# A change to a kernel

A Trainium2 kernel in raw Bass. Each change is traced through the code before it is run; then its result is given, and at the end why.

## The inputs

From the reference program:

~~~python
D_MODEL = 1024
BATCH = 1
SEQ = 256
DEPTH = 2
HEAD_DIM = 64
RET_HEADS = 4
FOX_HEADS = 4
RWKV_HEADS = 4
RET_W = RET_HEADS * HEAD_DIM
FOX_W = FOX_HEADS * HEAD_DIM
RWKV_W = RWKV_HEADS * HEAD_DIM
RET_CHUNK = 128
FOX_BLOCK = 128
ROPE_BASE = 10000.0
DECAY_LORA = 64
AAA_LORA = 64
GATE_LORA = 128
N_BRANCH = 3
D_FF = -(-(8 * D_MODEL) // (3 * 256)) * 256
NORM_EPS = 1e-6
RET_GN_EPS = 1e-5
RWKV_GN_EPS = 64e-5
RET_COLS = 4 * RET_W
FOX_COLS = 3 * FOX_W + FOX_HEADS
RWKV_COLS = 3 * RWKV_W + DECAY_LORA + AAA_LORA + GATE_LORA
GATE_COLS = N_BRANCH * D_MODEL
IN_COLS = RET_COLS + FOX_COLS + RWKV_COLS + GATE_COLS
GRID_W = 64
NQ_A = 4
NKV_A = 2
NQ_B = 4
NKV_B = 2
NH_C = 4
NQ_D = 4
NKV_D = 2
DIFF_DIM = HEAD_DIM // 2
BRANCH_W = 4 * HEAD_DIM
D_MIX = 4 * BRANCH_W
D_IN = (2 * NQ_A + 2 * NKV_A) * HEAD_DIM + (2 * NQ_B + 2 * NKV_B) * HEAD_DIM + 4 * NH_C * HEAD_DIM + (2 * NQ_D + 2 * NKV_D) * 2 * DIFF_DIM
Q_BLOCK = 128
WINDOW = 128
NA_KH = 8
NA_KW = 16
EPS = 1e-6
def setup_inputs(seed=0):
    out = dict(first_inputs(seed))
    for name, value in second_inputs(seed + 1).items():
        if name != "x":
            out[name + "_2"] = value
    return out
def setup_inputs(seed=0):
    import zlib
    import numpy as np
    out = dict(_drawn_inputs(seed))
    spreads = {}
    factors = {'ret_gn': 5.982,
     'fox_q_norm': 8.0,
     'fox_k_norm': 8.0,
     'rwkv_k_k': 8.0,
     'rwkv_k_a': 5.208,
     'rwkv_gn': 5.814,
     'norm_g_2': 6.055,
     'qn_a_2': 8.0,
     'kn_a_2': 8.0,
     'sink_b_2': 8.0,
     'rpb_c_2': 8.0,
     'lam_k1_2': 2.983,
     'lam_q2_2': 6.989,
     'lam_k2_2': 8.0,
     'subln_d_2': 8.0,
     'final_g_2': 2.783}
    for name, (base, spread) in spreads.items():
        noise = np.random.default_rng([zlib.crc32(name.encode()), seed]).standard_normal(out[name].shape)
        drawn = base * np.exp(spread * noise) if base else spread * noise
        out[name] = __import__('jax').numpy.asarray(drawn.astype(out[name].dtype))
    for name, factor in factors.items():
        out[name] = (out[name] * factor).astype(out[name].dtype)
    return out
~~~

## The kernel

This version passes the check below. Parts that the changes do not touch are left out, as marked.

~~~python
from contextlib import ExitStack
import numpy as np
import concourse.bass as bass
from concourse import mybir
F32 = mybir.dt.float32
F32R = mybir.dt.float32r
ALU = mybir.AluOpType
ACT = mybir.ActivationFunctionType
AX = mybir.AxisListType
P = 128
D = 1024
KT = D // P
S = 256
NT = S // P
DEPTH = 2
HD = 64
NH = 4
W4 = NH * HD
# ... lines 19 to 22 left out
CHUNK = 64
LEVELS = 6
RING = 6
# ... lines 26 to 49 left out
def constant_tables():
# ... lines 51 to 59 left out
    same = (j // CHUNK == i[None] // CHUNK)
    mid = j % CHUNK < CHUNK // 2
# ... lines 62 to 74 stand in the diff
        inv = (np.float32(10000.0) ** (-np.arange(n_half, dtype=np.float32) / np.float32(n_half))).astype(np.float32)
        ang = positions[:, None].astype(np.float32) * inv[None]
        c, s = np.cos(ang), np.sin(ang)
        return np.concatenate([c, c], 1), np.concatenate([-s, s], 1)
    def both(c, s, name):
# ... lines 80 to 100 left out
BRANCHES = [1, 0, 2]
# ... lines 102 to 114 left out
def put(ap, at, n):
    dims = [list(d) for d in ap.ap]
    dims.insert(at, [0, n])
    return bass.AP(tensor=ap.tensor, offset=ap.offset, ap=dims)
class Signal:
    def __init__(self, ctx, nc, name, per, step=1, credit=0):
        self.sem = ctx.enter_context(nc.semaphore(name)) if isinstance(name, str) else name
        self.per, self.step, self.credit = per, step, credit
    def after(self, layer, k):
        return self.sem, layer * (self.per * self.step) + (k + self.credit) * self.step
# ... lines 125 to 127 left out
def build(nc, x_in, w_in, w_fox, lora_w, p_all, w_out, w_gate_up, w_down, cols, vec1, mu, w_in2, w_out2,
          vec2, rpb, tables, out):
    with ExitStack() as ctx:
        def sb(name, shape):
            return ctx.enter_context(nc.sbuf_tensor(name, shape, F32))
        def sig(name, per, step=1, credit=0):
            return Signal(ctx, nc, name, per, step, credit)
        bank = [ctx.enter_context(nc.psum_tensor(f"bank{b}", [P, 512], F32)) for b in range(8)]
# ... lines 136 to 141 left out
        ring = sb("ring", [P, RING, 2048])
# ... lines 143 to 149 left out
        scratch = sb("scratch", [P, 14336])
        small = sb("small", [P, 512])
        tab, at = {}, 0
# ... lines 153 to 155 left out
        ident = tab["ident"]
# ... lines 157 to 162 left out
        gate = arena[:, 0:6144].rearrange("p (m s) -> p m s", m=24)
        rw = arena[:, 6144:8192].rearrange("p (t c) -> p t c", t=NT)
        z2 = arena[:, 0:NT * D_IN2].rearrange("p (t c) -> p t c", t=NT)
        def carve(base, *widths):
            got = []
            for w in widths:
                got.append(scratch[:, base:base + w])
                base += w
            return got
# ... lines 172 to 174 left out
        root = sb("root", [P, S])
# ... lines 176 to 182 left out
        in_high = [nc.alloc_sbuf_tensor_at(f"in_high{i}", [P, KT, 256], F32R, offset=ring_at + 8192 * (4 + i)) for i in range(2)]
        in_third = nc.alloc_sbuf_tensor_at("in_third", [P, KT, 256], F32R, offset=scratch_at + 4 * 2560)
        high2 = [(*in_high, in_third), (in_high[0], in_third, in_high[1])]
        in_low = [nc.alloc_sbuf_tensor_at(f"in_low{i}", [P, KT, 256], F32R, offset=ring_at + 8192 * i) for i in range(4)]
# ... lines 187 to 207 left out
        ring_in = [sig(f"ring_in{s}", U1[s], 16) for s in range(RING)]
# ... lines 209 to 217 left out
        in_hi = sig("in_high_done", 23)
        in_hi2 = goes_on(in_hi, G2)
        in_lo = sig("in_low_done", 23)
# ... lines 221 to 243 left out
        y_T = sig("y_T", 3)
# ... lines 245 to 279 left out
        rw_fc = sig("rw_fcopy", 1)
        rw_fd = sig("rw_fadd", 1)
        rw_fe = sig("rw_fexp", 1)
        rw_ep = sig("rw_ep", 1)
# ... lines 284 to 294 stand in the diff
        rt_q = sig("rt_q", 10)
        rt_qc = sig("rt_qc", 10)
        rt_ak = sig("rt_ak", 2)
# ... lines 298 to 313 stand in the diff
        mg = sig("merge_full", 12)
# ... lines 315 to 317 left out
        gt_n = sig("gates_scaled", 3)
# ... lines 319 to 350 left out
        passed = sig("passed", 0)
# ... lines 352 to 362 left out
        a_s = carve(10752, 1024)[0].rearrange("p (b c) -> p b c", b=2)
# ... lines 364 to 397 stand in the diff
        bias_raw = carve(4608, 2048)[0].rearrange("p (t h r c) -> p t h r c", t=NT, h=NH, r=4)
# ... lines 399 to 480 left out
        def _(pe):
# ... lines 482 to 512 left out
            def group(l, g):
                pe.wait_ge(*in_lo.after(l, g + 1))
                if g >= 4 and g % 2 == 0:
                    pe.wait_ge(*g_out.after(l, g - 2))
                for t in range(NT):
                    if g < PAIRED1:
                        last = half_pair(g, t, 2 * l)
                    else:
                        last = token_major(split_operands(g), bank[g % 4][:, t * 256:(t + 1) * 256], t)
                last.then_inc(g_full.sem, 1)
# ... lines 523 to 660 left out
            def rw_decay_sums(l):
                pe.wait_ge(*rw_lw.after(l, 1))
                for t in range(NT):
# ... lines 664 to 768 stand in the diff
                pe.wait_ge(*y_T.after(l, b + 1))
                s = SLOT1[23 + i]
                pe.wait_ge(*ring_in[s].after(l, SLOT1[:23 + i].count(s) + 1))
                w = ring[:, s, :].rearrange("p (k n) -> p k n", k=2)
# ... lines 773 to 1087 left out
        def _(act):
# ... lines 1089 to 1107 left out
            def in_split2(l, n):
                act.wait_ge(*ring_in2[n % 4].after(l, n // 4 + 1))
                f(high2[l][n % 3][:], ring[:, n % 4, :].rearrange("p (k n) -> p k n", k=KT), ACT.Copy).then_inc(in_hi2.sem, 1)
            def in_split(l, n, slots, done):
                act.wait_ge(*slots[n % 4].after(l, n // 4 + 1))
                f(in_high[n % 2][:], ring[:, n % 4, :].rearrange("p (k n) -> p k n", k=KT), ACT.Copy).then_inc(done.sem, 1)
# ... lines 1114 to 1120 stand in the diff
                if g == 0:
                    sums(2 * l)
                if g == 1:
                    act.wait_ge(*norms.root.after(2 * l, 1))
                b = bank[g % 4][:].rearrange("p (t c) -> p t c", t=2)
                if g < PAIRED1:
                    if g % 2:
                        to = rw[:, :, (g - 1) * 256:(g + 1) * 256] if g < 4 else rf[:, :, (g - 5) * 256:(g - 3) * 256]
                        for t in range(NT):
                            last = f(to[:, t], bank[(g - 1 + t) % 4][:], ACT.Copy, scale=rstd_x[:, t:t + 1])
                        last.then_inc(g_out.sem, 2)
                elif g < 11:
                    scaled(rf[:, :, (g - 4) * 256:(g - 3) * 256], b, rstd_x).then_inc(g_out.sem, 1)
# ... lines 1134 to 1140 stand in the diff
            def gate_tanh(l, i):
                act.wait_ge(*gt_n.after(l, i + 1))
                g_ = gate[:, 16 - 8 * i:24 - 8 * i, :]
                f(g_, g_, ACT.Tanh, scale=0.5).then_inc(gt.sem, 1)
            def y_copy(l, b, tp_s, to, from_bank, done, scale=1.0):
                act.wait_ge(*tp_s.after(l, b + 1))
                f(to, from_bank[:].rearrange("p (c s) -> p c s", c=2), ACT.Copy, scale=scale).then_inc(done.sem, 1)
# ... lines 1148 to 1171 left out
            for l in range(DEPTH):
# ... lines 1173 to 1191 left out
                f(w_g, bank[4][:], ACT.Copy).then_inc(rl_g.sem, 1)
# ... lines 1193 to 1195 left out
                f(w_ep, bank[5][:], ACT.Exp)
# ... lines 1197 to 1205 stand in the diff
                        act.wait_ge(*ret_tp.after(l, 2 * a + t + 1))
                        f(r_qkT[0:HD, a, :, t * P:(t + 1) * P], bank[4 + 2 * a + t][0:HD, :].rearrange("p (h s) -> p h s", h=NH),
                          ACT.Copy, scale=0.125 if a else 1.0).then_inc(ret_qk.sem, 1)
                act.wait_ge(*fox_x.after(l, 1))
                f(f_sp, f_sp, ACT.Exp)
                act.wait_ge(*rw_pre.after(l, 1))
                f(r_eg.rearrange("p (t c) -> p t c", t=NT), rf[:, :, 3 * W4:4 * W4], ACT.Tanh, scale=0.5).then_inc(ret_eg.sem, 1)
# ... lines 1213 to 1231 left out
                group(l, 13)
                copy(3)
# ... lines 1234 to 1264 stand in the diff
                y_copy(l, 2, y_tp, yT[:, 2], bank[4], y_T, 0.5)
                def high(part, it, half, use, used=None, pair=None):
                    act.wait_ge(*ring_in[3 * half + part].after(l, use + (FFN_BASE[3 * half + part] + 1)))
                    if used is not None:
                        act.wait_ge(*used)
                    f(w_split[part if pair is None else pair][:, 0, :], ring[:, 3 * half + part, :], ACT.Copy).then_inc(w_hi[part].sem, 1)
# ... lines 1271 to 1412 left out
        def _(dve):
            tt, ts, cp, red = nc.vector.tensor_tensor, nc.vector.tensor_scalar, nc.vector.tensor_copy, nc.vector.tensor_reduce
            stt, rec = nc.vector.scalar_tensor_tensor, nc.vector.reciprocal
# ... lines 1416 to 1445 left out
            def in_split2(l, n):
                dve.wait_ge(*in_hi2.after(l, n + 1))
                tt(in_low[n % 4][:], ring[:, n % 4, :].rearrange("p (k n) -> p k n", k=KT), high2[l][n % 3][:].bitcast(F32),
                   ALU.subtract).then_inc(in_lo2.sem, 1)
            def half_split2(l, n, half):
                dve.wait_ge(*in_hi2.after(l, n + 1))
                k = slice(4 * half, 4 * half + 4)
                last = tt(in_low[n % 4][:, k, :], ring[:, n % 4, :].rearrange("p (k n) -> p k n", k=KT)[:, k, :],
# ... lines 1454 to 1459 stand in the diff
                   ALU.subtract).then_inc(low.sem, 1)
            def rope(dst, t1, t2, src, heads, name, half):
                c, s = (tab[f"rope_{name}_{k}"].rearrange("p (t c) -> p t c", t=NT) for k in "cs")
# ... lines 1463 to 1477 left out
            def centre(dst, src, n, mean):
                red(mean, src, AX.X, ALU.add)
                fence()
                ts(mean, mean, 1.0 / HD, None, ALU.mult)
                fence()
                tt(dst, src, put(mean, 2, HD), ALU.subtract)
                fence()
            def attention(l, a, i0, n_items, comps, mask, sink=False, splits={}, between={}, causal=False, mixing={}):
                for n in range(n_items):
                    i = i0 + n
                    dve.wait_ge(*a.sc.after(l, i + 1))
                    src = bank[4 + n % 2][:]
                    w = seen(1, causal).stop
                    if mask is not None:
# ... lines 1492 to 1496 left out
                        src = a_s[:, n % 2, :]
# ... lines 1498 to 1502 left out
                    src = src.rearrange("p (t s) -> p t s", t=NT)
# ... lines 1504 to 1549 left out
            for l in range(DEPTH):
# ... lines 1551 to 1598 left out
                kk8 = w_kk.rearrange("p (g c) -> p g c", c=HD)
# ... lines 1600 to 1620 left out
                tt(heads(rows4(w_bon)), heads(v_), put(st[:, 64:72].rearrange("p (t h) -> p t h", t=NT), 3, HD), ALU.mult)
                dve.wait_ge(*rw_cum.after(l, 1))
# ... lines 1623 to 1638 stand in the diff
                fq = rf[:, :, FOX0:FOX0 + 2 * W4]
# ... lines 1640 to 1675 left out
                normalise(psum_[:, 0:8]).then_inc(y_ready.sem, 1)
# ... lines 1677 to 1687 stand in the diff
# ... lines 1688 to 1690 left out
                    src = bank[(23 + n) % 4][:].rearrange("p (f s) -> p f s", f=2)
                    g_, acc = (gate[:, 8 * c + 2 * f2:8 * c + 2 * f2 + 2, :] for c in (b, BRANCHES[0]))
                    if i == 0:
                        stt(g_, g_, 1.0, src, ALU.add, ALU.mult).then_inc(mg_out.sem, 1)
                        return
                    m = m_tmp[:, n % 2, :].rearrange("p (f s) -> p f s", f=2)
# ... lines 1697 to 1772 stand in the diff
                    dve.wait_ge(*rt_yrs.after(l, t + 1))
                    tt(y4, y4, put(s4, 2, HD), ALU.mult)
# ... lines 1775 to 1912 left out
                rope(q_rot, q_t1, q_t2, qk6(2560), 6, "half", 16).then_inc(b_rot.sem, 1)
# ... lines 1914 to 1951 left out
        def _(pool):
# ... lines 1953 to 1967 left out
            for l in range(DEPTH):
# ... lines 1969 to 1971 left out
# ... lines 1972 to 1990 stand in the diff
                norm(2 * l + 2)
            near = tab["near"].rearrange("p (t r c) -> p t r c", t=NT, r=4)
# ... lines 1993 to 2009 left out
        return np.concatenate([a[n].reshape(DEPTH, w) for n, w in zip(names, widths)], axis=1)
# ... lines 2011 to 2019 left out
        return np.concatenate([np.stack(halves, axis=1), by_columns(w, starts[paired:])], axis=1)
# ... lines 2021 to 2066 left out
~~~

## The check

Each version is built for the chip and then run in the instruction-level simulator with its race detector on. The run must end, and the outputs must be finite and agree with the reference within bounds. A version can fail by a data race, a semaphore race, a deadlock, NaN or inf, wrong values, a read of memory that it has not written, or a refusal by the build. The simulator fills memory that was never written with NaN and refuses most reads of bytes that still belong to an earlier tile.

## Change 1, to the kernel above

~~~diff
--- before.py
+++ after.py
@@ -62,13 +62,14 @@
     t["cum"] = same * ((j <= i[None]) * 1.0 - mid)
     t["sel"] = np.stack([(i // CHUNK == c) & ((i % CHUNK < CHUNK // 2) == m)
                          for c in range(2) for m in (True, False)], 1) * 1.0
-    strict, incl = same * (j < i[None]), same * (j <= i[None])
-    t["rmask"] = np.concatenate([strict, incl, strict, incl], 1)
+    m, c = j % CHUNK, np.arange(CHUNK)[None]
+    t["rmask"] = np.concatenate([m < c, m <= c], 1) * 1.0
+    t["id2"] = (m == c) * 1.0
     lev = []
     for l in range(LEVELS):
         s = 1 << l
-        lev.append((j // (2 * s) == i[None] // (2 * s)) & (j // s % 2 == 1) & (i[None] // s % 2 == 0))
-    t["lev0t"] = lev[0].T
+        lev.append((m // (2 * s) == c // (2 * s)) & (m // s % 2 == 1) & (c // s % 2 == 0))
+        lev.append((m // (2 * s) == c // (2 * s)) & (m // s % 2 == 0) & (c // s % 2 == 1))
     t["lev"] = np.concatenate(lev, 1)
     pos = np.arange(S, dtype=np.float32)
     def rope(n_half, positions):
@@ -284,11 +285,11 @@
         rw_cx = sig("rw_cx", 1)
         rw_ex = sig("rw_ex", 1)
         rw_pre = sig("rw_pre", 1)
-        rt_tp = sig("rt_tp", 8)
-        rt_T = sig("rt_T", 8)
-        rt_mat = sig("rt_mat", 8)
-        rt_msk = sig("rt_msk", 8)
-        rt_a = sig("rt_a", 2)
+        rt_tp = sig("rt_tp", 4)
+        rt_T = sig("rt_T", 4)
+        rt_mat = sig("rt_mat", 6)
+        rt_at = sig("rt_at", 2)
+        rt_msk = sig("rt_msk", 2)
         rt_t0 = sig("rt_t0", 2)
         rt_p = sig("rt_p", 10)
         rt_pc = sig("rt_pc", 10)
@@ -298,16 +299,13 @@
         rt_akc = sig("rt_akc", 2)
         rt_tx = sig("rt_tx", 2)
         rt_txc = sig("rt_txc", 2)
-        rt_zz = sig("rt_zz", 2)
-        rt_vz = sig("rt_vz", 2)
         rt_rq = sig("rt_rq", 2)
         rt_rqc = sig("rt_rqc", 2)
-        rt_g = sig("rt_g", 2)
-        rt_gc = sig("rt_gc", 2)
         rt_h = sig("rt_h", 2)
         rt_hc = sig("rt_hc", 2)
         rt_s = sig("rt_s", 3)
         rt_sm = sig("rt_sm", 2)
+        rt_yc = sig("rt_yc", 2)
         rt_y = sig("rt_y", 2)
         rt_ysq = sig("rt_ysq", 2)
         rt_yrs = sig("rt_yrs", 2)
@@ -364,34 +362,41 @@
         a_p = carve(11776, 1024)[0].rearrange("p (b c) -> p b c", b=2)
         a_pt = carve(12800, 1024)[0].rearrange("p (b c) -> p b c", b=2)
         a_y = carve(13824, 512)[0]
-        mats = scratch[:, 0:2048].rearrange("p (h c) -> p h c", h=NH)
+        m_ka = carve(0, 512)[0].rearrange("p (o i c) -> p o i c", o=2, i=2)
+        m_at = carve(512, 512)[0].rearrange("p (o a i c) -> p o a i c", o=2, a=2, i=2)
         lo, w_ex, w_t1, w_t2 = carve(0, 512, 512, 512, 512)
-        m_t, m_tt, m_p = (a.rearrange("p (h c) -> p h c", h=NH) for a in carve(2048, 512, 512, 512))
+        m_tt, m_pr = (carve(b, 512)[0].rearrange("p (s a i c) -> p s a i c", s=2, a=2, i=2) for b in (2048, 3072))
         w_ep, w_em, w_lw = carve(2048, 512, 512, 512)
         m_tz = carve(3584, 512)[0].rearrange("p (h c) -> p h c", h=NH)
         w_a = carve(3584, 512)[0]
         w_lw_a = carve(3072, 1024)[0]
-        m_g = carve(4096, 512)[0].rearrange("p (h c) -> p h c", h=NH)
+        m_g, m_rq = (a.rearrange("p (c i d) -> p c i d", c=2, i=2) for a in carve(4096, 256, 256))
         w_b = carve(4096, 512)[0]
-        m_h = carve(4608, 512)[0].rearrange("p (h c v) -> p h c v", h=NH, c=2)
+        m_h = carve(4608, 256)[0].rearrange("p (c i v) -> p c i v", c=2, i=2)
         w_kk = carve(4608, 512)[0]
-        m_art = carve(5120, 1024)[0].rearrange("p (h c) -> p h c", h=NH)
+        m_art = carve(5120, 512)[0].rearrange("p (i a s) -> p i a s", i=2, a=2)
         w_lT = carve(5120, 768)[0].rearrange("p (a s) -> p a s", a=3)
-        m_bT, m_kT = (a.rearrange("p (h c) -> p h c", h=NH) for a in carve(6144, 512, 512))
+        m_bk = carve(6144, 512)[0].rearrange("p (a i s) -> p a i s", a=2, i=2)
         w_g = carve(7168, 512)[0]
         w_bon = carve(7680, 512)[0]
         w_rt = carve(8192, 512)[0]
         w_mu = carve(9728, 1024)[0]
-        w_x = carve(8704, 1024)[0].rearrange("p (t h c) -> p t h c", t=NT, h=NH)
-        w_bt, w_kt = carve(9728, 512, 512)
-        m_s = carve(10752, 768)[0].rearrange("p (n h v) -> p n h v", n=3, h=NH)
+        w_x = carve(8704, 1024)[0].rearrange("p (t a h c) -> p t a h c", t=NT, a=2, h=NH)
+        w_kt = carve(10240, 512)[0]
         w_y, w_c2 = carve(11520, 512, 256)
         w_f3 = st[:, 424:488]
-        w_fs = w_f3[:, 0:32].rearrange("p (n h c) -> p n h c", n=NT, h=NH)
-        w_fe = w_f3[:, 32:44].rearrange("p (n h) -> p n h", n=3)
-        kept = sb("kept", [P, 2560])
-        m_zz, m_bz, m_vz = (kept[:, i * 512:(i + 1) * 512].rearrange("p (h c v) -> p h c v", h=NH, c=2) for i in range(3))
-        m_rq = kept[0:HD, 1536:2560].rearrange("p (h c s) -> p h c s", h=NH, c=2)
+        w_fs = w_f3[:, 0:16].rearrange("p (n i c) -> p n i c", n=NT, i=2)
+        w_fe = w_f3[:, 32:38].rearrange("p (n i) -> p n i", n=3)
+        kept = sb("kept", [P, 1792])
+        m_s = kept[:, 0:768].rearrange("p (n i v) -> p n i v", n=3, i=2)
+        m_bb = kept[:, 768:1792].rearrange("p (t a i o c) -> p t a i o c", t=NT, a=2, i=2, o=2)
+        w_bt = m_bb[:, :, 1]
+        def rows_of(half):
+            return slice(half * HD, half * HD + HD)
+        corners = [(0, 0), (1, 0), (0, 1), (1, 1)]
+        def head_cols(t, i, o=0, n=HD):
+            c = t * W4 + (2 * i + o) * HD
+            return slice(c, c + n)
         q_rot = carve(0, 768)[0].rearrange("p (t h c) -> p t h c", t=NT, h=6)
         q_t1 = carve(768, 768)[0].rearrange("p (t h c) -> p t h c", t=NT, h=6)
         q_T, k_T = (a.rearrange("p (h s) -> p h s", h=2) for a in carve(1536, 512, 512))
@@ -664,105 +669,150 @@
                     last = mm(bank[5][:, t * W4:(t + 1) * W4], tab["cum"], w_lw[:, t * W4:(t + 1) * W4], start=True, stop=True)
                 last.then_inc(rw_cum.sem, 1)
                 for t in range(NT):
-                    for h in range(NH):
-                        c = (t * NH + h) * 4
-                        last = mm(bank[6][0:HD, c:c + 4], w_lw[:, t * W4 + h * HD:t * W4 + (h + 1) * HD], tab["sel"],
-                                  start=True, stop=True)
+                    for i in range(2):
+                        c = (t * 2 + i) * 4
+                        last = mm(bank[6][:, c:c + 4], w_lw[:, head_cols(t, i, n=P)], tab["sel"], start=True, stop=True)
                 last.then_inc(rw_fs.sem, 1)
             def rt_transposes(l, t):
                 if t == 0:
                     pe.wait_ge(*rw_pre.after(l, 1))
                     pe.wait_ge(*y_ready.after(l, 2))
                 else:
-                    pe.wait_ge(*rt_ysq.after(l, t))
+                    pe.wait_ge(*rt_yc.after(l, t))
+                pe.sem_inc(passed.sem, 1)
+                for i in range(2):
+                    tp(bank[4][:, i * S:i * S + P], w_x[:, t, 0, 2 * i:2 * i + 2].rearrange("p h c -> p (h c)"), ident)
+                    last = tp(bank[4][:, i * S + P:i * S + S], w_rt[:, head_cols(t, i, n=P)], ident)
+                last.then_inc(rt_tp.sem, 1)
+                for i in range(2):
+                    tp(bank[5][:, i * P:(i + 1) * P], w_bt[:, t, i].rearrange("p o c -> p (o c)"), ident)
+                    last = tp(bank[5][:, S + i * P:S + (i + 1) * P], w_kt[:, head_cols(t, i, n=P)], ident)
+                last.then_inc(rt_tp.sem, 1)
+            def rt_matrices(l, t):
+                pe.wait_ge(*rt_T.after(l, 2 * t + 2))
+                if t == 0:
+                    pe.wait_ge(*y_T.after(l, 2))
+                else:
                     pe.wait_ge(*rt_s.after(l, 2))
-                    pe.wait_ge(*rt_hc.after(l, t))
-                pe.sem_inc(passed.sem, 1)
-                for h in range(NH):
-                    b = bank[4 + h // 2]
-                    c = (h % 2) * S
-                    tp(b[0:HD, c:c + P], w_x[:, t, h, 0:HD], ident)
-                    last = tp(b[0:HD, c + P:c + 2 * P], w_rt[:, t * W4 + h * HD:t * W4 + (h + 1) * HD], ident)
-                    if h % 2:
-                        last.then_inc(rt_tp.sem, 1)
-                for i, s in enumerate((w_bt, w_kt)):
-                    if t == 0:
-                        pe.wait_ge(*y_T.after(l, i + 1))
-                    for h in range(NH):
-                        last = tp(bank[6 + i][0:HD, h * P:(h + 1) * P], s[:, t * W4 + h * HD:t * W4 + (h + 1) * HD], ident)
-                    last.then_inc(rt_tp.sem, 1)
-            def rt_matrices(l, t):
-                pe.wait_ge(*rt_T.after(l, 4 * t + 4))
-                for h in range(NH):
-                    mm(bank[4 + h][:, 0:S], m_kT[0:HD, h, :], m_art[0:HD, h, :], start=True, stop=True)
-                    mm(bank[4 + h][:, S:2 * S], m_bT[0:HD, h, :], m_art[0:HD, h, :], start=True, stop=True)\
-                        .then_inc(rt_mat.sem, 1)
-                pe.wait_ge(*rt_msk.after(l, 4 * t + 1))
-                for h in range(NH):
-                    last = mm(bank[4][:, h * P:(h + 1) * P], m_art[0:HD, h, 0:P], m_bT[0:HD, h, :], start=True, stop=True)
-                last.then_inc(rt_a.sem, 1)
+                def a_(i, o, c):
+                    return m_art[rows_of(o), i, 0, rows_of(c)]
+                def ar(i, o, c):
+                    return m_art[rows_of(o), i, :, rows_of(c)]
+                def bk(a, i, o, c):
+                    return m_bk[rows_of(o), a, i, rows_of(c)]
+                def wide(b, o, c, at):
+                    return bank[b + o][rows_of(c), at:at + P].rearrange("p (a s) -> p a s", a=2)
+                for i in range(2):
+                    for o, c in corners:
+                        at = S + i * HD
+                        mm(bank[6 + o][rows_of(c ^ o), at:at + HD], a_(i, o, c), bk(0, i, o, c), start=True, stop=True)
+                for i in range(2):
+                    for o, c in corners:
+                        last = mm(wide(4, o, c, i * P), bk(0, i, o, c), ar(i, o, c), start=True, stop=True)
+                last.then_inc(rt_mat.sem, 1)
+                for i in range(2):
+                    for o, c in corners:
+                        mm(bank[6 + o][rows_of(c ^ o), i * HD:(i + 1) * HD], bk(0, i, o, c), a_(i, o, c), start=True, stop=True)
+                for i in range(2):
+                    for o, c in corners:
+                        at = P + i * HD
+                        last = mm(bank[6 + o][rows_of(c), at:at + HD], a_(i, o, c), bk(0, i, o, c), start=True, stop=True)
+                last.then_inc(rt_mat.sem, 1)
+                for i in range(2):
+                    for o, c in corners:
+                        last = mm(wide(4, o, c, S + i * P), bk(1, i, o, c), ar(i, o, c), start=True, stop=True)
+                last.then_inc(rt_mat.sem, 1)
             def rt_level_p(l, t, v):
-                pe.wait_ge(*rt_t0.after(l, t + 1))
                 if v == 1:
-                    pe.wait_ge(*rt_msk.after(l, 4 * t + 4))
-                if v > 1:
+                    pe.wait_ge(*rt_t0.after(l, t + 1))
+                    pe.wait_ge(*rt_at.after(l, t + 1))
+                else:
                     pe.wait_ge(*rt_qc.after(l, 5 * t + v - 1))
-                for h in range(NH):
-                    last = mm(bank[5][:, h * P:(h + 1) * P], mats[:, h, S:S + P], m_t[:, h, :], start=True, stop=True)
+                for i in range(2):
+                    if v < LEVELS - 1:
+                        for o, c in corners:
+                            w = c ^ o
+                            mm(bank[6 + w][rows_of(c), i * HD:(i + 1) * HD], m_at[rows_of(w), o, 0, i], m_tt[rows_of(w), c, 0, i],
+                               start=True, stop=True)
+                    for o, c in corners:
+                        w = c ^ o
+                        last = mm(bank[6 + c][rows_of(w), P + i * HD:P + (i + 1) * HD], m_at[rows_of(c), o, 1, i],
+                                  m_tt[rows_of(c), w, 1, i], start=True, stop=True)
                 last.then_inc(rt_p.sem, 1)
             def rt_level_q(l, t, v):
+                if v == 1:
+                    pe.wait_ge(*rt_msk.after(l, t + 1))
                 pe.wait_ge(*rt_pc.after(l, 5 * t + v))
-                for h in range(NH):
+                for i in range(2):
                     if v < LEVELS - 1:
-                        mm(bank[6][:, h * P:(h + 1) * P], m_tt[:, h, :], m_p[:, h, :], start=True, stop=True)
-                    last = mm(bank[7][:, h * P:(h + 1) * P], m_p[:, h, :], m_tt[:, h, :], start=True, stop=True)
+                        for o, c in corners:
+                            w = c ^ o
+                            mm(bank[4 + c][rows_of(w), i * HD:(i + 1) * HD], m_tt[rows_of(c), w, 1, i], m_pr[rows_of(c), w, 0, i],
+                               start=True, stop=True)
+                    for o, c in corners:
+                        w = c ^ o
+                        last = mm(bank[4 + w][rows_of(c), P + i * HD:P + (i + 1) * HD], m_tt[rows_of(w), c, 0, i],
+                                  m_pr[rows_of(w), c, 1, i], start=True, stop=True)
                 last.then_inc(rt_q.sem, 1)
+            def v_rows(t, i, o, c):
+                return rw[rows_of(c), t, 2 * W4 + (2 * i + o) * HD:2 * W4 + (2 * i + o + 1) * HD]
             def rt_ak_v(l, t):
-                for h in range(NH):
-                    last = mm(bank[4][:, h * HD:(h + 1) * HD], mats[:, h, 0:P], rw[:, t, 2 * W4 + h * HD:2 * W4 + (h + 1) * HD],
-                              start=True, stop=True)
+                for i in range(2):
+                    for c, o in corners:
+                        h = 2 * i + o
+                        last = mm(bank[6 + c][rows_of(c), h * HD:(h + 1) * HD], m_ka[rows_of(c), o, i, 0:HD], v_rows(t, i, o, c),
+                                  start=True, stop=True)
                 last.then_inc(rt_ak.sem, 1)
             def rt_solve(l, t):
                 pe.wait_ge(*rt_akc.after(l, t + 1))
                 pe.wait_ge(*rt_qc.after(l, 5 * t + 5))
-                for h in range(NH):
-                    last = mm(bank[5][:, h * P:(h + 1) * P], m_tt[:, h, :], w_x[:, t, h, :], start=True, stop=True)
+                for i in range(2):
+                    for c, o in corners:
+                        h = 2 * i + o
+                        last = mm(bank[4 + c][rows_of(c), h * P:(h + 1) * P].rearrange("p (a c) -> p a c", a=2),
+                                  m_tt[rows_of(c), c ^ o, 1, i], w_x[rows_of(c), t, :, h, :],
+                                  start=True, stop=True)
                 last.then_inc(rt_tx.sem, 1)
             def rt_chunk_terms(l, t):
                 pe.wait_ge(*rt_txc.after(l, t + 1))
-                for h in range(NH):
-                    last = mm(bank[6][0:HD, h * P:(h + 1) * P], m_tz[:, h, 0:HD], mats[:, h, 3 * P:4 * P], start=True, stop=True)
+                for i in range(2):
+                    for o, c in corners:
+                        mm(bank[4 + c][rows_of(o), i * HD:(i + 1) * HD], w_bt[rows_of(c), t, i, o], m_tz[rows_of(c), 2 * i + o, HD:P],
+                           start=True, stop=False)
+                    for o, c in corners:
+                        last = mm(bank[4 + c][rows_of(o), i * HD:(i + 1) * HD], w_kt[rows_of(c), head_cols(t, i, o)], v_rows(t, i, o, c),
+                                  start=False, stop=True)
+                last.then_inc(rt_h.sem, 1)
+                for i in range(2):
+                    for o, c in corners:
+                        last = mm(bank[6 + c][rows_of(o), i * P:(i + 1) * P].rearrange("p (a c) -> p a c", a=2),
+                                  m_tz[rows_of(c), 2 * i + o, 0:HD], m_bb[rows_of(c), t, :, i, o],
+                                  start=True, stop=True)
                 last.then_inc(rt_rq.sem, 1)
-                pe.wait_ge(*rt_vz.after(l, t + 1))
-                for h in range(NH):
-                    last = mm(bank[4][0:HD, h * P:(h + 1) * P], m_tz[:, h, 0:HD], m_bz[:, h], start=True, stop=True)
-                last.then_inc(rt_g.sem, 1)
-                pe.wait_ge(*rt_zz.after(l, t + 1))
-                for h in range(NH):
-                    c = slice(t * W4 + h * HD, t * W4 + (h + 1) * HD)
-                    mm(bank[5][0:HD, h * P:(h + 1) * P], w_bt[:, c], m_zz[:, h], start=True, stop=False)
-                    last = mm(bank[5][0:HD, h * P:(h + 1) * P], w_kt[:, c], m_vz[:, h], start=False, stop=True)
-                last.then_inc(rt_h.sem, 1)
             def rt_state(l, n):
                 pe.wait_ge(*rt_s.after(l, n))
-                pe.wait_ge(*rt_gc.after(l, n // 2 + 1))
                 pe.wait_ge(*rt_rqc.after(l, n // 2 + 1))
                 pe.sem_inc(passed.sem, 1)
-                for h in range(NH):
-                    last = mm(bank[6][0:HD, h * HD:(h + 1) * HD], m_g[0:HD, h, (n % 2) * HD:(n % 2 + 1) * HD],
-                              m_s[0:HD, n - 1, h, :], start=True, stop=True)
+                for i in range(2):
+                    for o in range(2):
+                        last = mm(bank[6][rows_of(o), S + i * HD:S + (i + 1) * HD], m_g[:, n % 2, i], m_s[:, n - 1, i, rows_of(o)],
+                                  start=True, stop=True)
                 last.then_inc(rt_sm.sem, 1)
             def rt_output(l, t):
                 pe.wait_ge(*rt_rqc.after(l, t + 1))
                 pe.wait_ge(*rt_s.after(l, 2 * t + 1))
-                for h in range(NH):
-                    o = bank[7][:, h * HD:(h + 1) * HD]
-                    v = rw[:, t, 2 * W4 + h * HD:2 * W4 + (h + 1) * HD]
-                    mm(o, mats[:, h, 3 * P:4 * P], m_tz[:, h, HD:P], start=True, stop=False)
-                    mm(o, mats[:, h, P:2 * P], v, start=False, stop=False)
-                    if t == 1:
-                        mm(o, m_rq[:, h, 0, :], m_s[0:HD, 1, h, :], start=False, stop=False)
-                    last = mm(o, m_rq[:, h, 1, :], m_s[0:HD, 2 * t, h, :], start=False, stop=True)
+                pe.wait_ge(*rt_hc.after(l, t + 1))
+                for i in range(2):
+                    for c in range(2):
+                        if 2 * t + c:
+                            mm(bank[4 + c][rows_of(c), i * P:(i + 1) * P], m_rq[:, c, i], m_s[:, 2 * t + c - 1, i], start=True, stop=False)
+                    for o in range(2):
+                        h = 2 * i + o
+                        y_ = [bank[4 + c][rows_of(c), h * HD:(h + 1) * HD] for c in range(2)]
+                        for c in range(2):
+                            mm(y_[c], m_bb[rows_of(c), t, 0, i, o], m_tz[rows_of(c), h, HD:P], start=2 * t + c == 0, stop=False)
+                        for c in range(2):
+                            last = mm(y_[c], m_ka[rows_of(c), o, i, HD:P], v_rows(t, i, o, c), start=False, stop=True)
                 last.then_inc(rt_y.sem, 1)
             def merge(l, i, blocks=range(4)):
                 b = BRANCHES[i]
@@ -1114,7 +1164,7 @@
             def fetch_x(l, saved, back):
                 act.wait_ge(*saved.after(l, 1))
                 act.dma_start(x[:], x_kept).then_inc(back.sem, 16)
-            def group(l, g):
+            def group(l, g, split=True):
                 act.wait_ge(*g_full.after(l, g + 1))
                 if g < 11:
                     in_split(l, g + 2, ring_in, in_hi)
@@ -1134,7 +1184,7 @@
                 else:
                     m = 2 * GATE_ORDER[g - 11]
                     f(gate[:, m:m + 2, :], b, ACT.Copy).then_inc(g_out.sem, 1)
-                if 11 <= g < 21:
+                if 11 <= g < 21 and split:
                     in_split(l, g + 2, ring_in, in_hi)
                 if g == 22:
                     fetch_x(l, x_saved, x_back)
@@ -1197,9 +1247,9 @@
                 f(w_em, bank[5][:], ACT.Exp, scale=-1.0)
                 f(w_ex, w_t1, ACT.Exp).then_inc(rw_ex.sem, 1)
                 act.wait_ge(*rw_fs.after(l, 1))
-                f(w_f3[0:HD, 0:32], bank[6][0:HD, 0:32], ACT.Copy).then_inc(rw_fc.sem, 1)
+                f(w_f3[:, 0:16], bank[6][:, 0:16], ACT.Copy).then_inc(rw_fc.sem, 1)
                 act.wait_ge(*rw_fd.after(l, 1))
-                f(w_fe[0:HD], w_fe[0:HD], ACT.Exp).then_inc(rw_fe.sem, 1)
+                f(w_fe, w_fe, ACT.Exp).then_inc(rw_fe.sem, 1)
                 group(l, 9)
                 for a in range(2):
                     for t in range(NT):
@@ -1234,31 +1284,45 @@
                 y_copy(l, 0, y_tp, yT[:, 0], bank[6], y_T, 0.25)
                 y_copy(l, 1, y_tp, yT[:, 1], bank[7], y_T, 0.5)
                 for t in range(NT):
-                    for h2 in range(2):
-                        act.wait_ge(*rt_tp.after(l, 4 * t + h2 + 1))
-                        f(m_art[0:HD, 2 * h2:2 * h2 + 2, :], bank[4 + h2][0:HD, :].rearrange("p (h c) -> p h c", h=2), ACT.Copy)\
-                            .then_inc(rt_T.sem, 1)
-                    for i, m in enumerate((m_bT, m_kT)):
-                        act.wait_ge(*rt_tp.after(l, 4 * t + 3 + i))
-                        f(m[0:HD], bank[6 + i][0:HD, :].rearrange("p (h c) -> p h c", h=NH), ACT.Copy).then_inc(rt_T.sem, 1)
+                    for i, to in enumerate((m_art, m_bk)):
+                        act.wait_ge(*rt_tp.after(l, 2 * t + i + 1))
+                        f(to, bank[4 + i][:].rearrange("p (a b s) -> p a b s", a=2, b=2), ACT.Copy).then_inc(rt_T.sem, 1)
                     if t == 0:
                         group(l, 14)
+                    act.wait_ge(*rt_mat.after(l, 3 * t + 2))
+                    for o in range(2):
+                        last = f(m_at[:, o], bank[6 + o][:, 0:S].rearrange("p (a i c) -> p a i c", a=2, i=2), ACT.Copy)
+                    last.then_inc(rt_at.sem, 1)
+                    if t == 0:
                         group(l, 15)
+                        group(l, 16)
                         gate_tanh(l, 0)
-                        group(l, 16)
-                        group(l, 17)
+                        group(l, 17, split=False)
                     else:
                         group(l, 19)
                         group(l, 20)
                         gate_tanh(l, 1)
                         group(l, 21)
                     act.wait_ge(*rt_ak.after(l, t + 1))
-                    f(w_x[:, t, :, HD:P], bank[4][:, 0:W4].rearrange("p (h v) -> p h v", h=NH), ACT.Copy)\
-                        .then_inc(rt_akc.sem, 1)
-                    if t == 1:
+                    for c in range(2):
+                        last = f(w_x[rows_of(c), t, 1], bank[6 + c][rows_of(c), 0:W4].rearrange("p (h v) -> p h v", h=NH), ACT.Copy)
+                    last.then_inc(rt_akc.sem, 1)
+                    if t == 0:
+                        in_split(l, 19, ring_in, in_hi)
+                    else:
                         group(l, 22)
                     act.wait_ge(*rt_tx.after(l, t + 1))
-                    f(m_tz, bank[5][:].rearrange("p (h c) -> p h c", h=NH), ACT.Copy).then_inc(rt_txc.sem, 1)
+                    for c in range(2):
+                        last = f(m_tz[rows_of(c)], bank[4 + c][rows_of(c), :].rearrange("p (h c) -> p h c", h=NH), ACT.Copy)
+                    last.then_inc(rt_txc.sem, 1)
+                    act.wait_ge(*rt_h.after(l, t + 1))
+                    for c in range(2):
+                        last = f(m_h[:, c], bank[4 + c][:, 0:P].rearrange("p (i v) -> p i v", i=2), ACT.Copy)
+                    last.then_inc(rt_hc.sem, 1)
+                    act.wait_ge(*rt_y.after(l, t + 1))
+                    for c in range(2):
+                        last = f(w_y[rows_of(c), t * W4:(t + 1) * W4], bank[4 + c][rows_of(c), 0:W4], ACT.Copy)
+                    last.then_inc(rt_yc.sem, 1)
                     if t == 0:
                         group(l, 18)
                 gate_tanh(l, 2)
@@ -1454,6 +1518,13 @@
                           high2[l][n % 3][:, k, :].bitcast(F32), ALU.subtract)
                 if half:
                     last.then_inc(in_lo2.sem, 1)
+            def half_split(l, n, half):
+                dve.wait_ge(*in_hi.after(l, n + 1))
+                k = slice(4 * half, 4 * half + 4)
+                last = tt(in_low[n % 4][:, k, :], ring[:, n % 4, :].rearrange("p (k n) -> p k n", k=KT)[:, k, :],
+                          in_high[n % 2][:, k, :].bitcast(F32), ALU.subtract)
+                if half:
+                    last.then_inc(in_lo.sem, 1)
             def in_split(l, n, high, low):
                 dve.wait_ge(*high.after(l, n + 1))
                 tt(in_low[n % 4][:], ring[:, n % 4, :].rearrange("p (k n) -> p k n", k=KT), in_high[n % 2][:].bitcast(F32),
@@ -1623,16 +1694,17 @@
                 tt(w_t1, bank[5][:], w_lw, ALU.subtract).then_inc(rw_cx.sem, 1)
                 in_split(l, 10, in_hi, in_lo)
                 dve.wait_ge(*rw_fc.after(l, 1))
-                fs = w_fs[0:HD]
-                tt(w_fe[0:HD, 0], fs[:, 0, :, 1], fs[:, 0, :, 2], ALU.add)
-                tt(w_fe[0:HD, 1], fs[:, 0, :, 3], fs[:, 1, :, 0], ALU.add)
-                tt(w_fe[0:HD, 2], fs[:, 1, :, 1], fs[:, 1, :, 2], ALU.add).then_inc(rw_fd.sem, 1)
+                fs = w_fs
+                tt(w_fe[:, 0], fs[:, 0, :, 1], fs[:, 0, :, 2], ALU.add)
+                tt(w_fe[:, 1], fs[:, 0, :, 3], fs[:, 1, :, 0], ALU.add)
+                tt(w_fe[:, 2], fs[:, 1, :, 1], fs[:, 1, :, 2], ALU.add).then_inc(rw_fd.sem, 1)
                 dve.wait_ge(*rw_ex.after(l, 1))
                 tt(rows4(w_rt), r_, rows4(w_ep), ALU.mult)
                 for t in range(NT):
-                    stt(w_x[:, t, :, 0:HD], kk8[:, 4 * t:4 * t + 4], -1.0, w_ex.rearrange("p (g c) -> p g c", c=HD)[:, 4 * t:4 * t + 4],
+                    stt(w_x[:, t, 0], kk8[:, 4 * t:4 * t + 4], -1.0, w_ex.rearrange("p (g c) -> p g c", c=HD)[:, 4 * t:4 * t + 4],
                         ALU.mult, ALU.mult)
-                tt(w_bt, w_b, w_em, ALU.mult)
+                for t in range(NT):
+                    tt(w_bt[:, t], *(v[:, t * W4:(t + 1) * W4].rearrange("p (i o c) -> p i o c", i=2, o=2) for v in (w_b, w_em)), ALU.mult)
                 tt(rows4(w_kt), k_, rows4(w_em), ALU.mult).then_inc(rw_pre.sem, 1)
                 in_split(l, 11, in_hi, in_lo)
                 dve.wait_ge(*g_out.after(l, 10))
@@ -1677,11 +1749,14 @@
                 in_split(l, 15, in_hi, in_lo)
                 def four(ap):
                     return ap.rearrange("p (h c) -> p h c", h=NH)
-                def gate_scale(l, i):
+                def gate_scale(l, i, half):
                     dve.wait_ge(*g_out.after(l, 15 + 4 * i))
-                    g_ = gate[:, 16 - 8 * i:24 - 8 * i, :]
-                    tt(g_, g_, put(root[:], 1, 8), ALU.mult).then_inc(gt_n.sem, 1)
-                lev = [tab["lev"][:, v * P:(v + 1) * P] for v in range(LEVELS)]
+                    g_ = gate[:, 16 - 8 * i + 4 * half:20 - 8 * i + 4 * half, :]
+                    last = tt(g_, g_, put(root[:], 1, 4), ALU.mult)
+                    if half:
+                        last.then_inc(gt_n.sem, 1)
+                lev = [tab["lev"][:, v * P:(v + 1) * P].rearrange("p (a c) -> p a c", a=2) for v in range(LEVELS)]
+                strict_incl, id2 = tab["rmask"], tab["id2"]
                 def merged(n):
                     i, f2 = divmod(n, 4)
                     b = BRANCHES[i]
@@ -1697,76 +1772,89 @@
                     stt(m, g_, 1.0, src, ALU.add, ALU.mult)
                     fence()
                     tt(acc if i == 1 else mT[:, 2 * f2:2 * f2 + 2, :], acc, m, ALU.add).then_inc(mg_out.sem, 1)
-                slots = ({1: lambda: gate_scale(l, 0), 2: lambda: in_split(l, 17, in_hi, in_lo), 4: lambda: in_split(l, 18, in_hi, in_lo)},
-                         {1: lambda: in_split(l, 21, in_hi, in_lo), 2: lambda: gate_scale(l, 1), 3: lambda: in_split(l, 22, in_hi, in_lo)})
+                after_p = ({1: lambda: half_split(l, 16, 1), 2: lambda: half_split(l, 17, 0), 3: lambda: gate_scale(l, 0, 1),
+                            4: lambda: half_split(l, 18, 0)},
+                           {2: lambda: half_split(l, 21, 1), 3: lambda: gate_scale(l, 1, 1), 4: lambda: half_split(l, 22, 1)})
+                after_q = ({1: lambda: gate_scale(l, 0, 0), 2: lambda: half_split(l, 17, 1), 4: lambda: half_split(l, 18, 1)},
+                           {1: lambda: half_split(l, 21, 0), 2: lambda: gate_scale(l, 1, 0), 3: lambda: half_split(l, 22, 0)})
                 for t in range(NT):
                     if t == 1:
                         in_split(l, 20, in_hi, in_lo)
-                    for h in range(NH):
-                        dve.wait_ge(*rt_mat.after(l, 4 * t + h + 1))
-                        tt(mats[:, h, :], bank[4 + h][:], tab["rmask"], ALU.mult).then_inc(rt_msk.sem, 1)
-                    dve.wait_ge(*rt_a.after(l, t + 1))
-                    tt(m_t, four(bank[4][:]), put(lev[0], 1, NH), ALU.mult)
+                    dve.wait_ge(*rt_mat.after(l, 3 * t + 1))
+                    for o, c in corners:
+                        w = rows_of(c ^ o)
+                        tt(m_tt[w, c, 0], bank[6 + o][w, S:S + P].rearrange("p (i c) -> p i c", i=2), put(lev[0][w, 0], 1, 2), ALU.mult)
+                    bk_ar = [bank[4 + o][:].rearrange("p (b i a c) -> p b i a c", b=2, i=2, a=2) for o in range(2)]
+                    for o, c in corners:
+                        w = rows_of(c)
+                        tt(m_tt[w, c ^ o, 1], bk_ar[o][w, 0, :, 0], put(lev[0][w, 1], 1, 2), ALU.mult)
                     fence()
-                    tt(m_tt, mats[:, :, S:S + P], put(tab["lev0t"], 1, NH), ALU.mult)
-                    fence()
-                    tt(m_t, m_t, put(ident, 1, NH), ALU.add)
-                    tt(m_tt, m_tt, put(ident, 1, NH), ALU.add).then_inc(rt_t0.sem, 1)
+                    eight = m_tt.rearrange("p s a i c -> p (s a i) c")
+                    tt(eight, eight, put(id2, 1, 8), ALU.add).then_inc(rt_t0.sem, 1)
+                    dve.wait_ge(*rt_mat.after(l, 3 * t + 3))
+                    for o in range(2):
+                        tt(m_ka[:, o], bank[4 + o][:, S:2 * S].rearrange("p (i c) -> p i c", i=2), put(strict_incl, 1, 2), ALU.mult)
+                        last = tt(m_bb[:, t, 0, :, o], bk_ar[o][:, 0, :, 1], put(strict_incl[:, HD:P], 1, 2), ALU.mult)
+                    last.then_inc(rt_msk.sem, 1)
                     if t == 0:
-                        in_split(l, 16, in_hi, in_lo)
+                        half_split(l, 16, 0)
                     for v in range(1, LEVELS):
+                        kinds = slice(0 if v < LEVELS - 1 else 1, 2)
+                        both = [[b[:, 0:S].rearrange("p (a i c) -> p a i c", a=2, i=2)[:, kinds] for b in bank[4 + n:6 + n]] for n in (2, 0)]
                         dve.wait_ge(*rt_p.after(l, 5 * t + v))
-                        tt(m_p, four(bank[5][:]), put(lev[v], 1, NH), ALU.mult).then_inc(rt_pc.sem, 1)
-                        if v in slots[t]:
-                            slots[t][v]()
+                        for s in range(2):
+                            last = tt(m_pr[:, s, kinds], both[0][s], put(lev[v][:, kinds], 2, 2), ALU.mult)
+                        last.then_inc(rt_pc.sem, 1)
+                        if v in after_p[t]:
+                            after_p[t][v]()
                         dve.wait_ge(*rt_q.after(l, 5 * t + v))
-                        if v < LEVELS - 1:
-                            tt(m_t, m_t, four(bank[6][:]), ALU.add)
-                        tt(m_tt, m_tt, four(bank[7][:]), ALU.add).then_inc(rt_qc.sem, 1)
-                    dve.wait_ge(*rt_txc.after(l, t + 1))
-                    for c in range(2):
-                        q = slice(c * CHUNK, (c + 1) * CHUNK)
-                        last = cp(m_zz[q, :, c, :], m_tz[q, :, HD:P])
-                    last.then_inc(rt_zz.sem, 1)
-                    if t == 1:
+                        for s in range(2):
+                            last = tt(m_tt[:, s, kinds], m_tt[:, s, kinds], both[1][s], ALU.add)
+                        last.then_inc(rt_qc.sem, 1)
+                        if v in after_q[t]:
+                            after_q[t][v]()
+                    if t == 0:
+                        in_split(l, 19, in_hi, in_lo)
+                    else:
                         merged(0)
+                    def state(n, source):
+                        for o in range(2):
+                            w = rows_of(o)
+                            last = tt(m_s[w, n, :, w], source[w], put(w_fe[w, n], 2, HD), ALU.mult)
+                        last.then_inc(rt_s.sem, 1)
+                    if t == 0:
+                        dve.wait_ge(*rt_hc.after(l, 1))
+                        dve.wait_ge(*rw_fe.after(l, 1))
+                        state(0, m_h[:, 0])
                     dve.wait_ge(*rt_rq.after(l, t + 1))
                     for c in range(2):
-                        q = slice(c * CHUNK, (c + 1) * CHUNK)
-                        last = tt(m_rq[:, :, c, q], four(bank[6][0:HD, :])[:, :, q], m_art[0:HD, :, P + c * CHUNK:P + (c + 1) * CHUNK], ALU.add)
+                        src = bank[6 + c][:, 0:S].rearrange("p (i a c) -> p i a c", i=2, a=2)
+                        tt(m_rq[:, c], src[:, :, 0], m_art[:, :, 1, rows_of(c)], ALU.add)
+                        last = tt(m_g[:, c], src[:, :, 1], put(id2, 1, 2), ALU.add)
                     last.then_inc(rt_rqc.sem, 1)
-                    dve.wait_ge(*rt_g.after(l, t + 1))
-                    tt(m_g[0:HD].rearrange("p h (c v) -> p (h c) v", c=2), bank[4][0:HD, :].rearrange("p (g v) -> p g v", v=HD),
-                       put(ident[0:HD, 0:HD], 1, 8), ALU.add).then_inc(rt_gc.sem, 1)
-                    dve.wait_ge(*rt_h.after(l, t + 1))
-                    cp(m_h[0:HD], bank[5][0:HD, :].rearrange("p (h c v) -> p h c v", h=NH, c=2)).then_inc(rt_hc.sem, 1)
-                    fence()
-                    def state(n, source):
-                        tt(m_s[0:HD, n], source, put(w_fe[0:HD, n], 2, HD), ALU.mult).then_inc(rt_s.sem, 1)
                     def state_step(n, c):
+                        dve.wait_ge(*rt_hc.after(l, n // 2 + 1))
                         dve.wait_ge(*rt_sm.after(l, n))
-                        a = w_c2[0:HD].rearrange("p (h v) -> p h v", h=NH)
-                        tt(a, bank[6][0:HD, 0:W4].rearrange("p (h v) -> p h v", h=NH), m_h[0:HD, :, c, :], ALU.add)
+                        a = w_c2[:, 0:P].rearrange("p (i v) -> p i v", i=2)
+                        tt(a, bank[6][:, S:S + P].rearrange("p (i v) -> p i v", i=2), m_h[:, c], ALU.add)
                         fence()
                         state(n, a)
                     if t == 0:
-                        dve.wait_ge(*rw_fe.after(l, 1))
-                        state(0, m_h[0:HD, :, 0, :])
-                        in_split(l, 19, in_hi, in_lo)
                         state_step(1, 1)
                     else:
                         merged(1)
                         state_step(2, 0)
                         merged(2)
-                        gate_scale(l, 2)
+                        gate_scale(l, 2, 0)
+                        gate_scale(l, 2, 1)
                     fence()
-                    dve.wait_ge(*rt_y.after(l, t + 1))
+                    dve.wait_ge(*rt_yc.after(l, t + 1))
                     y = w_y[:, t * W4:(t + 1) * W4]
                     y4 = y.rearrange("p (h c) -> p h c", h=NH)
                     c4 = w_c2.rearrange("p (h c) -> p h c", h=NH)
                     s4 = st[:, 72 + 8 * t:76 + 8 * t]
                     r4 = st[:, 88 + 8 * t:92 + 8 * t]
-                    centre(y4, bank[7][:, 0:W4].rearrange("p (h c) -> p h c", h=NH), 4, r4)
+                    centre(y4, y4, 4, r4)
                     head_sums(c4, y4, r4).then_inc(rt_ysq.sem, 1)
                     if t == 1:
                         merged(3)
@@ -1972,19 +2060,7 @@
                 inverse_root(st[:, 16:32], st[:, 0:16], 1.0 / HD, 1e-6, fox_rstd)
                 pool.wait_ge(*ret_var.after(l, 1))
                 inverse_root(st[:, 40:48], st[:, 32:40], 1.0 / HD, 1e-5, ret_rstd)
-                pool.wait_ge(*rw_pre.after(l, 1))
                 for t in range(NT):
-                    if t:
-                        pool.wait_ge(*rt_h.after(l, t))
-                    pool.sem_inc(passed.sem, 1)
-                    pool.drain()
-                    for c in range(2):
-                        q = slice(c * CHUNK, (c + 1) * CHUNK)
-                        nc.gpsimd.tensor_copy(m_bz[q, :, c, :], w_bt[q, t * W4:(t + 1) * W4].rearrange("p (h v) -> p h v", h=NH))
-                        last = nc.gpsimd.tensor_copy(m_vz[q, :, c, :], rw[q, t, 2 * W4:3 * W4].rearrange("p (h v) -> p h v", h=NH))
-                    pool.drain()
-                    last = nc.gpsimd.memset(small[0:1, 8:9], 0.0)
-                    last.then_inc(rt_vz.sem, 1)
                     pool.wait_ge(*rt_ysq.after(l, t + 1))
                     inverse_root(st[:, 72 + 8 * t:76 + 8 * t], st[:, 88 + 8 * t:92 + 8 * t], 1.0 / HD, 64e-5, rt_yrs)
                 norm(2 * l + 1)
~~~

### Trace

1. The diff in order.
   - Tables: `rmask` narrows to [128,128]; `id2` is new, 64 wide; `lev` becomes 12 masks of 64 columns (768, equal to `LEVELS * P`); `lev0t` goes.
   - Signals: `rt_tp`, `rt_T` 4; `rt_mat` 6; `rt_msk` 2; new `rt_at`, `rt_yc`; `rt_zz`, `rt_vz`, `rt_g`, `rt_gc` and `rt_a` go.
   - Buffers: `m_ka`, `m_at`, `m_tt`, `m_pr`, `m_g`, `m_rq`, `m_h`, `m_art`, `m_bk` in scratch; `m_s`, `m_bb` in `kept` (1792 wide).
   - PE: 64x64 chunk products in banks 4 to 7, heads as (i, o).
   - ACT: copies of transposes, `m_at`, `w_x`, `m_tz`, `m_h`, `w_y`; split 19 deferred.
   - DVE: half splits, masks, levels, states.
   - Pool: copies to `m_bz`, `m_vz` removed with their wait and drains.

2. Shapes. `m_ka` 2·2·128 = 512 columns at 0; `m_at` 2·2·2·64 = 512 at 512; `m_tt` 512 at 2048; `m_pr` 512 at 3072; `m_tz` 512 at 3584; `m_g`, `m_rq` 256 each at 4096; `m_h` 256 at 4608; `m_art` 512 at 5120; `m_bk` 512 at 6144. None overlap. In `kept`, `m_s` takes 0:768 and `m_bb` 768:1792, which fills it. The buffer shrinks, so space is no concern.

3. Does the block placement agree between writer and reader? Take o=1, c=0, so w=1. The first product lands in bank 7, rows 64:128, at column 256 and is stored in `m_tt[w, c, 0]`: rows 64:128, slot 0, orientation T. The second orientation is bank 5 rows 0:64, stored at `m_tt[w, c ^ o, 1]`: rows 0:64, slot 1. Level P writes `bank[6 + w][rows_of(c)...]`, bank 7 rows 0:64, giving `m_pr` slot 1 rows 0:64. Level Q reads `m_pr[rows_of(c), w, 0, i]`, the same place, and writes bank 4 rows 64:128, which DVE adds to `m_tt` slot 0 rows 64:128. It matches.

4. Is the transposed update the transpose of the direct one? Direct: T·mask(A·T). The other forms Tᵀ·mask(Aᵀ·Tᵀ), the transpose of mask(T·A)·T. T is block diagonal at size s, so both equal T·mask(A)·T. At v=5 only kind 1 is made, from `m_tt` kind 0 finished at v=4; `rt_solve` reads only kind 1. Closed.

5. Chunk terms. `m_bb[rows_of(c), t, :, i, o]` is [64,2,64]: masked b·r and b. The output, bank 6+c viewed as (i a c), feeds `m_rq` (plus r from `m_art[:, :, 1, rows_of(c)]`) and `m_g` (plus `id2`, which tests partition mod 64). `rt_state` n=1 reads `m_g[:, 1]` and `m_s[:, 0]`; n=2 reads `m_g[:, 0]` of t=1 and `m_s[:, 1]`. The contraction is over 128 rows, so the off-diagonal blocks of `m_s`, never written by `state`, must be zero. The old `m_zz` at `kept` 0:512 also needed zeros in its unwritten halves; the initialising lines are left out, so this stays unconfirmed.

6. Accumulation bits. In `rt_chunk_terms` the four open groups use banks 4+c and rows of o: four different bank and quadrant sets. In `rt_output` at t=0, c=1 starts bank 5 rows 64:128 over 128 columns and later products have `start=False`; c=0 starts each 64-column head in bank 4 after the previous head's group is complete. At t=1 both start from `m_rq`. No start clears an open sum.

7. Row tiles. In the 64-row products each bank of a pair takes one contraction half: `bank[6 + o]` with rows of o, `bank[6 + c]` with rows of c, `bank[6 + w]` with rows of w. The PE-against-PE collision does not arise within a phase. DVE SBUF pairs such as `m_s[w...]`, `w_fe[w, n]` start on the same partition.

8. t=0 to t=1 reuse. Transposes wait `rt_yc` 1, after ACT has read banks 4 and 5. ACT overwrites `m_art` after `rt_tp` 3; PE reached that after `rt_output`, which waited for `rt_rqc` 1, DVE's last use of `m_art`. Matrices wait `rt_s` 2, past DVE's bank 6 read in `state_step(1, 1)`. Closed.

9. Splits. `half_split(l,16,1)` after P of v=1 gives `in_lo` 17; ACT group 16 then makes `in_hi` 19 for `half_split(l,18,0)` at v=4. `gate_tanh(l,0)` needs the half-1 scale at v=3, which needs `g_out` 15, reached by group 14. Split 19 comes after `rt_akc`; DVE asks for it after v=5. t=1 runs alike: group 19 feeds split 21, group 20 feeds split 22. No cycle in the printed lines; PE's call order is left out.

10. Now `rt_matrices` by bank. Batch one writes banks 6 and 7, columns 256:384 (`at = S + i * HD`), and banks 4 and 5, columns 0:256; then `last.then_inc(rt_mat.sem, 1)`, making it 1. DVE passes `dve.wait_ge(*rt_mat.after(l, 3 * t + 1))` and reads `bank[6 + o][w, S:S + P]` for four corners, then `bk_ar[o][w, 0, :, 0]` in banks 4 and 5. What holds PE meanwhile? The next statement is `mm(bank[6 + o][rows_of(c ^ o), i * HD:(i + 1) * HD], ...)`, into the same banks 6 and 7 at columns 0:128, then 128:256, with no wait. The third batch writes `wide(4, o, c, S + i * P)`, banks 4 and 5, again with no wait. The first wait in PE's printed code against this DVE work is `rt_t0` in `rt_level_p`, after all these batches.

11. Do disjoint columns save it? The Trainium skill's PSUM page says a TensorE write and a VectorE read on one bank and 32-partition quadrant collide even at disjoint columns, and that guarding must be by bank and quadrant. Batch two covers both halves of the partitions of banks 6 and 7; DVE's four reads also cover both. Nothing separates them by quadrant either.

12. A second pair: after `rt_mat` 2, ACT copies `bank[6 + o][:, 0:S]` into `m_at`, while DVE may still be reading `bank[6 + o][w, S:S + P]`. ACT waits only for PE. The PSUM page counts a read against a read as a collision as well. The replaced code wrote both halves of `bank[4 + h]` before its increment, moved to another bank, and waited for `rt_msk` before returning to bank 4.

13. Other new phases keep to banks: Q at v=1 waits `rt_msk`, P at v=1 waits `rt_t0` and `rt_at`, `rt_output` waits `rt_hc`, and `rt_state` waits `rt_rqc`.

14. Weighing. Algebra, placement and reuse hold. The fault met first is in `rt_matrices` at layer 0, t=0: PE's second batch in banks 6 and 7 is unordered with DVE's level-0 reads, followed by ACT against DVE there, and PE's third batch in banks 4 and 5. The byte ranges are disjoint, so a detector that looks only at bytes would let it through; one that covers bank conflicts would stop it. The forecast is a PSUM bank conflict, with the zeros of `m_s` as a lesser open point.

Verdict before the run: it fails with a data race (chance of passing: 42 in 100).

### Result

The version failed with a data race.

~~~text
PsumBankConflict: PSUM bank conflict (core 0): DVE READ(bank6) and the earlier PE WRITE(bank6) both use PSUM bank 6, partitions 0-31, and nothing orders them: the earlier instruction is PE instruction #670 and engine DVE is only synchronized with PE instructions through #657.
Prior Instruction I-1172 :  PE Matmult out=[dt.float32@bank6_set+192:[[512, 64], [1, 64]]] in=[dt.float32@scratch_set+6272:[[14336, 64], [1, 64]], dt.float32@scratch_set+5376:[[14336, 64], [1, 64]]] start_tensor_calc=True stop_tensor_calc=True tile_size=(64, 64) tile_position=(0, 0) 
Current Instruction I-7795 : DVE TensorTensor wait:S[rt_mat]>=1 out=[dt.float32@scratch_set+2048:[[14336, 64], [1, 128]]] in=[dt.float32@bank6_set+256:[[512, 64], [1, 128]], dt.float32@table_set+967:[[5447, 64], [0, 2], [1, 64]]] op=AluOpType.mult 
~~~

## Why change 1 failed

Another version passed the same check. Against the failing version (the hunks that bear on the fault; 3 others are left out):

~~~diff
--- before.py
+++ after.py
@@ -705,7 +704,7 @@
                 for i in range(2):
                     for o, c in corners:
                         at = S + i * HD
-                        mm(bank[6 + o][rows_of(c ^ o), at:at + HD], a_(i, o, c), bk(0, i, o, c), start=True, stop=True)
+                        mm(bank[4 + o][rows_of(c ^ o), at:at + HD], a_(i, o, c), bk(0, i, o, c), start=True, stop=True)
                 for i in range(2):
                     for o, c in corners:
                         last = mm(wide(4, o, c, i * P), bk(0, i, o, c), ar(i, o, c), start=True, stop=True)
@@ -716,15 +715,14 @@
                 for i in range(2):
                     for o, c in corners:
                         at = P + i * HD
-                        last = mm(bank[6 + o][rows_of(c), at:at + HD], a_(i, o, c), bk(0, i, o, c), start=True, stop=True)
-                last.then_inc(rt_mat.sem, 1)
+                        mm(bank[6 + o][rows_of(c), at:at + HD], a_(i, o, c), bk(0, i, o, c), start=True, stop=True)
                 for i in range(2):
                     for o, c in corners:
-                        last = mm(wide(4, o, c, S + i * P), bk(1, i, o, c), ar(i, o, c), start=True, stop=True)
+                        last = mm(wide(6, o, c, S + i * P), bk(1, i, o, c), ar(i, o, c), start=True, stop=True)
                 last.then_inc(rt_mat.sem, 1)
             def rt_level_p(l, t, v):
                 if v == 1:
-                    pe.wait_ge(*rt_t0.after(l, t + 1))
+                    pe.wait_ge(*rt_msk.after(l, t + 1))
                     pe.wait_ge(*rt_at.after(l, t + 1))
                 else:
                     pe.wait_ge(*rt_qc.after(l, 5 * t + v - 1))
@@ -1289,7 +1285,7 @@
                         f(to, bank[4 + i][:].rearrange("p (a b s) -> p a b s", a=2, b=2), ACT.Copy).then_inc(rt_T.sem, 1)
                     if t == 0:
                         group(l, 14)
-                    act.wait_ge(*rt_mat.after(l, 3 * t + 2))
+                    act.wait_ge(*rt_mat.after(l, 2 * t + 2))
                     for o in range(2):
                         last = f(m_at[:, o], bank[6 + o][:, 0:S].rearrange("p (a i c) -> p a i c", a=2, i=2), ACT.Copy)
                     last.then_inc(rt_at.sem, 1)
@@ -1780,20 +1776,20 @@
                 for t in range(NT):
                     if t == 1:
                         in_split(l, 20, in_hi, in_lo)
-                    dve.wait_ge(*rt_mat.after(l, 3 * t + 1))
+                    dve.wait_ge(*rt_mat.after(l, 2 * t + 1))
                     for o, c in corners:
                         w = rows_of(c ^ o)
-                        tt(m_tt[w, c, 0], bank[6 + o][w, S:S + P].rearrange("p (i c) -> p i c", i=2), put(lev[0][w, 0], 1, 2), ALU.mult)
+                        tt(m_tt[w, c, 0], bank[4 + o][w, S:S + P].rearrange("p (i c) -> p i c", i=2), put(lev[0][w, 0], 1, 2), ALU.mult)
                     bk_ar = [bank[4 + o][:].rearrange("p (b i a c) -> p b i a c", b=2, i=2, a=2) for o in range(2)]
                     for o, c in corners:
                         w = rows_of(c)
                         tt(m_tt[w, c ^ o, 1], bk_ar[o][w, 0, :, 0], put(lev[0][w, 1], 1, 2), ALU.mult)
                     fence()
                     eight = m_tt.rearrange("p s a i c -> p (s a i) c")
-                    tt(eight, eight, put(id2, 1, 8), ALU.add).then_inc(rt_t0.sem, 1)
-                    dve.wait_ge(*rt_mat.after(l, 3 * t + 3))
+                    tt(eight, eight, put(id2, 1, 8), ALU.add)
+                    dve.wait_ge(*rt_at.after(l, t + 1))
                     for o in range(2):
-                        tt(m_ka[:, o], bank[4 + o][:, S:2 * S].rearrange("p (i c) -> p i c", i=2), put(strict_incl, 1, 2), ALU.mult)
+                        tt(m_ka[:, o], bank[6 + o][:, S:2 * S].rearrange("p (i c) -> p i c", i=2), put(strict_incl, 1, 2), ALU.mult)
                         last = tt(m_bb[:, t, 0, :, o], bk_ar[o][:, 0, :, 1], put(strict_incl[:, HD:P], 1, 2), ALU.mult)
                     last.then_inc(rt_msk.sem, 1)
                     if t == 0:
~~~

`rt_matrices` increments `rt_mat` to 1 after its first batch. DVE, waiting on `rt_mat.after(l, 3 * t + 1)`, then reads `bank[6 + o][w, S:S + P]` (bank 6, column 256). PE meets no wait and goes on into the same banks. The message's PE write at `bank6_set+192` is the loop with `at = P + i * HD`, i=1, o=0, c=0: its operands 6272 and 5376 are `m_bk` and `m_art` at i=1. Eight plus five matmuls after #657 give #670, as reported.

The columns are disjoint, but the deciding rule, stated by the message and by the Trainium skill's PSUM page, is bank and 32-partition quadrant.

The repair puts everything DVE reads at `rt_mat` 1 in banks 4 and 5 (`bank[4 + o]`), and moves the third batch to `wide(6, ...)`. PE then writes only banks 6 and 7. DVE reads those after `rt_at`, hence after ACT's copy, and PE re-enters them after `rt_msk` and `rt_at`. That cures the fault.

A chip would be exposed too: the page reports `PSUM_COLLISION` with status 1004 and mostly wrong read data where such accesses overlap. Not run on a chip.

The trace in hindsight. The forecast was right. Step 10 decided it, naming the DVE read and the unguarded second PE batch in banks 6 and 7; step 11 supplied the bank and quadrant rule. The further faults it named, ACT's `m_at` copy beside DVE's read of banks 6 and 7 (step 12) and the third batch in banks 4 and 5 (step 10), were real in the code though not reported; the passing version has neither. Step 5 left the zeros of `m_s` to omitted lines, and step 9 left PE's call order to them; the passing version, whose printed hunks touch neither, suggests that both hold in the simulator, though three of its hunks are not shown.

To carry over. When a change lets TensorE signal one batch early and carry on, list the banks and quadrants its next batches write and those the signalled reader still reads; disjoint columns of one bank do not separate them.
